# A change to a kernel

A Trainium2 kernel in raw Bass. Each change is traced through the code before it is run; then its result is given, and at the end why.

## The inputs

From the reference program:

~~~python
D_MODEL = 1024
BATCH = 1
SEQ = 256
DEPTH = 1
EPS = 1e-6
CONV_WIDTH = D_MODEL
CONV_K = 3
GDN_HEADS = 8
GDN_DK = 128
GDN_DV = 128
GDN_CONV_K = 4
GDN_CHUNK = 64
GDN_QK = GDN_HEADS * GDN_DK
GDN_VW = GDN_HEADS * GDN_DV
D_FF = 256 * ((8 * D_MODEL // 3 + 255) // 256)
FFN_CONV_K = 3
IN_SPLITS = (CONV_WIDTH, CONV_WIDTH, CONV_WIDTH, GDN_QK, GDN_QK, GDN_VW, GDN_VW, GDN_HEADS, GDN_HEADS, D_MODEL, D_MODEL)
IN_WIDTH = sum(IN_SPLITS)
N_HEADS_A = 8
HEAD_DIM_A = 64
ROPE_DIM_A = HEAD_DIM_A // 4
NOPE_DIM_A = HEAD_DIM_A - ROPE_DIM_A
KV_RANK = 128
IDX_HEADS = 8
IDX_DIM = 32
IDX_ROPE_DIM = IDX_DIM // 4
TOPK_MAX = 256
N_HEADS_B = 8
HEAD_DIM_B = 64
WIDTH_A = N_HEADS_A * HEAD_DIM_A
WIDTH_B = N_HEADS_B * HEAD_DIM_B
MIX_WIDTH = WIDTH_A + WIDTH_B
Q_BLOCK = 128
ROPE_THETA = 500000.0
PEER_HEADS = 8
N_KEYS = 128
N_EXPERTS = N_KEYS * N_KEYS
PEER_KEY_DIM = 128
PEER_TOPK = 16
PEER_CHUNK = 128
IN_COLS = sum(IN_SIZES)
_drawn_inputs = setup_inputs
def setup_inputs(seed=0):
    out = dict(first_inputs(seed))
    for name, value in second_inputs(seed + 1).items():
        if name != "x":
            out[name + "_2"] = value
    return out
def setup_inputs(seed=0):
    import zlib
    import numpy as np
    out = dict(_drawn_inputs(seed))
    spreads = {}
    factors = {'gdn_norm_g': 5.913,
     'norm_ffn_g': 3.335,
     'g_mix_2': 2.732,
     'g_kv_2': 7.882,
     'g_out_a_2': 8.0,
     'g_out_b_2': 8.0,
     'g_ffn_2': 5.813}
    for name, (base, spread) in spreads.items():
        noise = np.random.default_rng([zlib.crc32(name.encode()), seed]).standard_normal(out[name].shape)
        drawn = base * np.exp(spread * noise) if base else spread * noise
        out[name] = jnp.asarray(drawn.astype(out[name].dtype))
    for name, factor in factors.items():
        out[name] = (out[name] * factor).astype(out[name].dtype)
    return out
~~~

## The kernel

This version passes the check below. Parts that the changes do not touch are left out, as marked.

~~~python
from contextlib import ExitStack
import numpy as np
import concourse.bass as bass
from concourse import mybir
F32 = mybir.dt.float32
U32 = mybir.dt.uint32
I32 = mybir.dt.int32
ALU = mybir.AluOpType
ACT = mybir.ActivationFunctionType
AX = mybir.AxisListType
P = 128
S = 256
NT = S // P
D = 1024
KT = D // P
# ... lines 16 to 24 left out
FT = FF // P
BANK = 512
# ... lines 27 to 30 left out
C_ID, C_ONE = 0, P
# ... lines 32 to 69 left out
VT = -(-VROWS // P)
# ... lines 71 to 81 left out
UPS = FT // 2
INPUTS = """x norm_mix_g w_in conv_a_w gdn_conv_w gdn_A_log gdn_dt_bias gdn_norm_g w_a_out w_b_out w_o norm_ffn_g
w_up ffn_conv_w w_down norm_final_g c_2 positions_2 w_ada_2 b_ada_2 g_mix_2 w_in_2 g_kv_2 w_uk_2 w_uv_2 b_forget_2
g_out_a_2 g_out_b_2 w_out_2 g_ffn_2 w_peer_q_2 peer_keys1_2 peer_keys2_2 g_final_2""".split()
SEMAPHORES = """const_in const_rest vec_first vec_in rt0_done row_in eps_done vt_ready vt_done rt_done xn_done tr_done hTa hTd pair_ready silu_done
ab_ready ab_dve ab_act gates_done gt_ready gt_done sq_done sum_ready sqrt_done qk_done rows_out rows_in row_done qd_done
# ... lines 88 to 94 stand in the diff
class Chain:
    def __init__(self, eng, sem):
        self.eng, self.sem, self.n = eng, sem, 0
    def __call__(self, ins):
        ins.then_inc(self.sem, 1)
# ... lines 100 to 106 stand in the diff
def att_tick(step):
    return 30 + 5 * step
def att_heads(pr):
    return (4 * (pr % 2) + pr // 2, 4 * (pr % 2) + pr // 2 + 2)
def pair_table():
# ... lines 112 to 116 left out
    turns = [len(range(b, PAIR0, 4)) for b in range(4)]
    table, wide, at = {}, 4, PAIR0
# ... lines 119 to 125 left out
        at += 1
    return table
PAIR = pair_table()
# ... lines 129 to 135 stand in the diff
    free, table, held, known = list(range(SLOTS)), [], {}, SLOTS
    for g in range(SETS):
        for j in range(JOIN.get(g, 0)):
# ... lines 139 to 142 left out
        turn, before = held.get(i, (0, None))
# ... lines 144 to 147 left out
def weight_blocks(A):
# ... lines 149 to 151 left out
    count = {}
    def add(name, src, k, n, signal, by):
        count[signal] = count.get(signal, 0) + by
        out.append((name, src, k, n, signal, count[signal]))
    def inp(name, half):
        c = at[name] + half * BANK
        add(name, w_in[:, :, c:c + BANK], KT, BANK, "pair_ready", 2)
    for name in ("q", "k", "v"):
        inp(name, 0), inp(name, 1)
    add("ab", w_in[:, :, 7168:7184], KT, 16, "ab_ready", 1)
# ... lines 162 to 167 left out
    for name, w in (("wa", "w_a_out"), ("wb", "w_b_out"), ("wo", "w_o")):
        for half in range(2):
            src = A[w][0].rearrange("(k p) n -> p k n", p=P)[:, :, half * BANK:(half + 1) * BANK]
            add(name, src, KT, BANK, *(("wo_ready", 3 if half == 0 else 1) if name == "wo" else ("pair_ready", 2)))
    up = A["w_up"][0].rearrange("(k p) (g n) -> p k g n", p=P, g=2)
    down = A["w_down"][0].rearrange("(k p) n -> p k n", p=P)
    for m in range(UPS):
        if m in (0, UPS - 1):
            count["pair_ready"] += 9 if m else 4
        add("up", up[:, :, :, 2 * P * m:2 * P * (m + 1)], KT, 4 * P, "pair_ready", 2)
        if m % 2 == 0 and m >= 2:
            add("down", down[:, 2 * m - 4:2 * m, :], 4, D, "down_ready", 2)
    add("down", down[:, FT - 2:FT, :], 2, D, "down_ready", 0)
    w2 = A["w_in_2"][0].rearrange("(k p) n -> p k n", p=P)
    def until(name, src, n, signal, count):
        out.append((name, src, KT, n, signal, count))
# ... lines 184 to 195 left out
PIECE_FROM += [(w, c, 256) for w in ("w_out_2", "w_peer_q_2") for c in range(0, D, 256)]
# ... lines 197 to 203 left out
PIECE_DONE = [("piece_used", 1)] + [("pair_ready", PAIR[n][0] + 1) for n in ("tok1", "qb1a", "qb1b", "kb1a", "kb1b")] + [
# ... lines 205 to 207 left out
def program(nc, A, out):
    ctx = ExitStack()
    with ctx:
# ... lines 211 to 215 left out
        vec = sb("vec", [P, VT * P])
        x = sb("x", [P, NT, D])
        xc = sb("xc", [P, D + NT * D])
# ... lines 219 to 229 left out
        first_slot = sb("first_slot", [P, 2 * D])
        psum = ctx.enter_context(nc.psum_tensor("psum", [P, 8 * BANK], F32))
        bank = [psum[:, i * BANK:(i + 1) * BANK] for i in range(8)]
        h2 = [psum[:, 4 * BANK:6 * BANK], psum[:, 2 * BANK:4 * BANK]]
        early = xc[:, 0:E_END]
        xn = xc[:, D:].rearrange("p (t d) -> p t d", t=NT)
        ident = cst[:, C_ID:C_ID + P]
        ones = cst[:, C_ONE:C_ONE + P]
        def region(kb, n):
            return arena[:, kb * 256:kb * 256 + n]
# ... lines 240 to 246 left out
        kept = nc.dram_tensor("rows_kept", (H, 2, S), F32).ap()
# ... lines 248 to 252 left out
        DT, LT, X, XT, Vb = (heads16(62 + 8 * i) for i in range(5))
# ... lines 254 to 264 left out
        sg = region(30, 1024).rearrange("p (r u s) -> p r u s", r=2, u=2)
        nfg = region(90, D)
        ada = [region(34 + 16 * i, 4096).rearrange("p (k n) -> p k n", k=KT) for i in range(2)]
        acc = region(66, 6 * D)
# ... lines 269 to 274 stand in the diff
        vb = region(12, NT * BANK).rearrange("p (t n) -> p t n", t=NT)
        ikT = region(16, S)
        iqT = region(17, 2 * P).rearrange("p (b s) -> p b s", b=2)
        latT, latn = region(18, 2 * P)[:, 0:P], region(18, 2 * P)[:, P:2 * P]
# ... lines 279 to 301 left out
        gffn, gfin, keys = region(82, D), region(82, D), region(86, P)
# ... lines 303 to 319 left out
        spare = region(28, D)
# ... lines 321 to 326 left out
        bank_free = [sem(f"bank_free{i}") for i in range(4)]
# ... lines 328 to 347 left out
        def emptied(eng, name):
            _, b, turn = PAIR[name]
            eng.wait_ge(bank_free[b], turn + 1)
        def empties(name):
            return bank_free[PAIR[name][1]]
        def vcol(name, i):
            c = VEC[name][0] + i
            return vec[:, c:c + 1]
        block = ctx.enter_context(nc.Block())
        @block.sync
        def _(sp):
            for t in range(NT):
                sp.dma_start(x[:, t, :], A["x"][0, t * P:(t + 1) * P, :]).then_inc(x0_in[t], 16)
            sp.dma_start(cst[:, 0:C_NEG], A["consts"][:, 0:C_NEG]).then_inc(s["const_in"], 16)
            def vector_rows(pieces, signal):
                for name, row, m, r0 in pieces:
# ... lines 364 to 366 left out
                    if len(flat.shape) == 1:
                        flat = flat.unsqueeze(0)
                    src = flat.rearrange("a (r c) -> (a r) c", c=P)
                    t, r = divmod(row, P)
                    sp.dma_start(vrow[r:r + m, t, :], src[r0:r0 + m, :]).then_inc(s[signal], 16)
# ... lines 372 to 374 left out
            for i, (name, src, k, cols, _, _) in enumerate(blocks):
                if i >= NS:
                    sp.wait_ge(s[blocks[i - NS][4]], blocks[i - NS][5])
                if i == 12:
                    sp.wait_ge(s["gates_done"], 1)
                    sp.dma_start(kept[:, :, :], small[:, 4:6, :]).then_inc(s["rows_out"], 16)
                    sp.wait_ge(s["rows_out"], 16)
                    sp.dma_start(region(94, 16 * S), kept.rearrange("h g s -> (h g s)").partition_broadcast(P)).then_inc(s["rows_in"], 16)
                if name == "ab":
                    for g in range(2):
                        sp.dma_start(ab[:, :, 32 * g:32 * g + H], src[:, :, g * H:(g + 1) * H]).then_inc(w_in[i % NS], 16)
                elif name == "up":
                    for g in range(2):
                        half = slot(i)[:, :, g * 2 * P:(g + 1) * 2 * P]
                        sp.dma_start(half, src[:, :, g, :]).then_inc(w_in[i % NS], 16)
                else:
                    sp.dma_start(slot(i), src).then_inc(w_in[i % NS], 16)
                if i == 1:
                    vector_rows(VEC_PIECES[VEC_FIRST:], "vec_in")
                    for j, par in enumerate(("gdn_A_log", "gdn_dt_bias")):
                        sp.dma_start(gate_par[:, j:j + 1], A[par].rearrange("a h -> h a")).then_inc(s["vec_in"], 16)
                    sp.dma_start(gate_par[:, 3:4], A["b_forget_2"].rearrange("a h -> h a")).then_inc(s["vec_in"], 16)
                    sp.dma_start(posi[:, :], A["positions_2"][0].rearrange("(t p) -> p t", p=P),
                                 allow_slow_non_contiguous=True).then_inc(s["vec_in"], 16)
                if i == 2:
                    sp.dma_start(cst[:, C_NEG:], A["consts"][:, C_NEG:C_END]).then_inc(s["const_rest"], 16)
                    sp.dma_start(early, A["consts"][:, C_END:]).then_inc(s["const_rest"], 16)
                if name == "up":
                    ups += 1
                    for j in ADA_AT.get(ups - 2, ()):
                        if j >= 2:
                            sp.wait_ge(s["ada_used"], j - 1)
                        sp.dma_start(ada[j % 2], w_ada[:, :, j * BANK:(j + 1) * BANK]).then_inc(ada_in[j % 2], 16)
                if name == "tok":
                    sp.wait_ge(s["wuk_zero"], 1)
# ... lines 410 to 416 stand in the diff
                    sp.wait_ge(s["ada_used"], 12)
                    for j in range(2):
                        sp.dma_start(piece_land(j), pieces[j]).then_inc(p_in[j % 2], 16)
                if name == "wo" and blocks[i - 1][0] == "wo":
                    sp.wait_ge(s["mix_done"], 4)
                    sp.dma_start(nfg, A["norm_final_g"].partition_broadcast(P)).then_inc(s["row_in"], 16)
            for j in range(2, len(pieces)):
                signal, count = PIECE_DONE[j - 2]
                sp.wait_ge(s[signal], count)
                sp.dma_start(piece_land(j), pieces[j]).then_inc(p_in[j % 2], 16)
            sp.wait_ge(s["eid_done"], H)
            sp.dma_start(gfin, A["g_final_2"].partition_broadcast(P)).then_inc(s["fin_row_in"], 16)
            sp.wait_ge(s["final_done"], 1)
            sp.dma_start(out[0, 0:P, :], x[:, 0, :]).then_inc(s["out_done"], 16)
            for half in range(2):
                sp.wait_ge(s["final_done"], 2 + half)
                c = slice(half * BANK, (half + 1) * BANK)
                sp.dma_start(out[0, P:S, c], x[:, 1, c]).then_inc(s["out_done"], 16)
            sp.wait_ge(s["out_done"], 48)
        @block.tensor
        def _(pe):
# ... lines 438 to 440 left out
            def wide(i, act):
                weights(i)
                for half in range(2):
                    p = pairs[0]
                    if p >= 4:
                        pe.wait_ge(bank_free[p % 4], p // 4)
# ... lines 447 to 453 left out
            def claim():
                p = pairs[0]
                if p >= 4:
                    pe.wait_ge(bank_free[p % 4], p // 4)
# ... lines 458 to 473 stand in the diff
                    p = claim()
                    for j in range(4):
                        mm = nc.tensor.transpose(bank[p % 4][:, j * P:(j + 1) * P], xn[:, t, (4 * b + j) * P:(4 * b + j + 1) * P], ident)
                    mm.then_inc(s["pair_ready"], 1)
            def wide_by_tile(i, act, first):
                for t in range(NT):
                    if t:
                        turn_tile(1)
                    for b in range(2):
                        pe.wait_ge(bank_free[(first + 2 * t + b) % 4], first // 4 + 1)
# ... lines 484 to 497 left out
            nc.tensor.transpose(bank[0][:, 0:P], vrow[:, 0, :], ident).then_inc(s["vt_ready"], 1)
            for t in range(NT):
                pe.wait_ge(s["xn_done"], t + 1)
                for b in range(4):
                    for j in range(2):
                        k = 2 * b + j
                        mm = nc.tensor.transpose(bank[4 + b][:, (2 * j + t) * P:(2 * j + t + 1) * P], xn[:, t, k * P:(k + 1) * P], ident)
# ... lines 505 to 590 left out
            for b in range(4):
                pe.wait_ge(bank_free[b], 9)
# ... lines 593 to 641 left out
            for b in range(4):
                nc.tensor.matmul(bank[4 + b][:, :], ones, sq[:, b * BANK:(b + 1) * BANK],
# ... lines 644 to 661 left out
            for m in range(UPS):
# ... lines 663 to 668 left out
                downs = [m - 2, m - 1] if m % 2 == 0 and 2 <= m < UPS - 1 else []
                for step in downs:
# ... lines 671 to 680 left out
                                                      start=f == 0, stop=f == FT - 1)
                        if t == NT - 1:
                            mm.then_inc(s["down_ready"], 1)
# ... lines 684 to 691 stand in the diff
            at = {"tok": i, "qb": i + 1, "kb": i + 2, "qa": i + 3, "vb": i + 4, "wout": i + 5, "wpq": i + 7}
            assert i + 9 == len(blocks)
            tiles_of = [slice(t * P, (t + 1) * P) for t in range(NT)]
            def claim_bank(name):
# ... lines 696 to 698 left out
                pe.wait_ge(bank_free[b], turn)
# ... lines 700 to 703 left out
            def turn(name, t, k0, rows_done):
                pe.wait_ge(s["xn_done"], rows_done)
                o = claim_bank(name)
                for j in range(4):
                    mm = nc.tensor.transpose(o[:, j * P:(j + 1) * P], xn[:, t, (k0 + j) * P:(k0 + j + 1) * P], ident)
# ... lines 709 to 742 left out
            def forget(t):
                o = claim_bank(f"fb{t}")
                pe.wait_ge(s["small_in"], 48)
# ... lines 746 to 748 left out
            def index_rows(t):
                pe.wait_ge(s["lat_done"], t + 1)
# ... lines 751 to 762 left out
            def queries_a(t):
                pe.wait_ge(s["rope_done"], 3 * t + 3)
# ... lines 765 to 778 left out
                nc.tensor.matmul(o[:, :], latT, wuv, start=True, stop=True).then_inc(s["pair_ready"], 1)
# ... lines 780 to 808 left out
            def mixed(t, unit):
                br, pr = unit < 4, unit % 4
                if unit == 0:
# ... lines 812 to 814 left out
                    else:
                        for b in (2, 3):
                            pe.wait_ge(bank_free[b], max(v[2] for v in PAIR.values() if v[1] == b) + 1)
# ... lines 818 to 887 left out
            pe.wait_ge(s["ffg_in"], 48)
            o = claim_bank("key")
            nc.tensor.transpose(o[:, 0:P], keys, ident).then_inc(s["pair_ready"], 1)
# ... lines 891 to 959 left out
                    nc.tensor.matmul(o[:, 0:P], qpT[r, h, :], keysT[r, :], start=True, stop=True).then_inc(s["pair_ready"], 1)
# ... lines 961 to 1027 left out
        def _(act):
            chain = Chain(act, s["act_chain"])
            A_ = nc.scalar.activation
            def first_stats():
                A_(stat[:, 4:5], eps[:, 0:1], ACT.Sqrt)
                for t in range(NT):
# ... lines 1034 to 1036 left out
                    A_(stat[:, 4 + t:5 + t], stat[:, t:t + 1], ACT.Sqrt, scale=1.0 / D, bias=eps[:, 0:1]).then_inc(s["rt_done" if t else "rt0_done"], 1)
            def tile_stats(t, ready, each=2):
# ... lines 1039 to 1041 left out
                A_(stat[:, 4 + t:5 + t], stat[:, t:t + 1], ACT.Sqrt, scale=1.0 / D, bias=eps[:, 0:1]).then_inc(s["rt_done"], 1)
            def norm_evac(n, scale, bias=None):
                for b in range(2):
                    act.wait_ge(s["tr_done"], 4 * n + b + 1)
                    for f in range(2):
                        k = 2 * b + f
                        src = bank[4 + b][:, f * S:(f + 1) * S]
                        if bias is None:
                            A_(hT[:, k, :], src, ACT.Copy, scale=scale(k)).then_inc(s["hTa"], 1)
# ... lines 1051 to 1056 left out
            for p in range(12):
                act.wait_ge(bank_free[p % 4], p // 4 + 1)
# ... lines 1059 to 1064 left out
            def evac(p, dst, f, func):
                A_(dst[:, f:f + 2, :], pair(p), func).then_inc(bank_free[p % 4], 1)
            act.wait_ge(s["angle_done"], 1)
            A_(trig[:, 3, :], trig[:, 0, :], ACT.Sin).then_inc(s["sin_done"], 1)
# ... lines 1069 to 1087 left out
            for p in range(16, 18):
                evac(p, ya, 2 * (p - 16), ACT.Copy)
# ... lines 1090 to 1092 left out
            for b in range(4):
                act.wait_ge(s["row_done"], b + 1)
                part = DT.rearrange("p (t h) c -> p t h c", t=NT)[:, :, 2 * b:2 * b + 2, :]
                A_(part, part, ACT.Exp).then_inc(s["dexp_done"], 1)
            for p in range(22, 24):
                evac(p, ya, 4 + 2 * (p - 22), ACT.Copy)
            for p in range(28, 36):
                evac(p, sga if p < 32 else sgb, 2 * ((p - 28) % 4), ACT.Sigmoid)
                if p == 29:
                    for g in range(4):
                        act.wait_ge(s["xx_ready"], g + 1)
                        A_(X[:, 4 * g:4 * g + 4, :], bank[4 + g][:, :], ACT.Copy).then_inc(s["x_done"], 1)
            for lv in range(LEVELS - LEVEL0):
                for g in range(4):
                    act.wait_ge(s["lq_ready"], 4 * lv + g + 1)
                    A_(Qs[:, 4 * g:4 * g + 4, :], bank[4 + g][:, :], ACT.Copy).then_inc(s["lq_used"], 1)
            for g in range(4):
                act.wait_ge(s["u_ready"], g + 1)
                A_(u[:, 4 * g:4 * g + 4, :], bank[4 + g][:, :], ACT.Copy).then_inc(s["u_done"], 1)
            for g in range(2):
                act.wait_ge(s["w_ready"], g + 1)
                A_(wT[:, 4 * g:4 * g + 4, :], bank[g][:, :], ACT.Copy).then_inc(s["w_done"], 1)
            for g in range(2):
                act.wait_ge(s["s1_ready"], g + 1)
                A_(S1[:, 4 * g:4 * g + 4, :], bank[2 + g][:, :], ACT.Copy).then_inc(s["s1_done"], 1)
            for n in range(4):
# ... lines 1119 to 1121 left out
                A_(oT[:, 4 * g:4 * g + 4, t * P:(t + 1) * P], src, ACT.Copy).then_inc(s["o_done"], 1)
# ... lines 1123 to 1128 left out
            for t in range(NT):
                tile_stats(t, "x1_done")
                act.wait_ge(s["pair_ready"], NORM0 + 2 * t + 1)
                for k in range(4):
                    ins = A_(hT[:, k, t * P:(t + 1) * P], bank[2 * t][:, k * P:(k + 1) * P], ACT.Copy, scale=vcol("norm_ffn_g", k))
# ... lines 1134 to 1144 stand in the diff
                A_(sg[:, m % 2, :, :], raw2[:, (2 * m) % 4, :, :], ACT.Silu).then_inc(s["up_silu"], 1)
            def turn_evac(name, t, scale, bias=None):
                act.wait_ge(s["pair_ready"], filled(name))
                for k in range(4):
                    src = bank_of(name)[:, k * P:(k + 1) * P]
                    dst = hT[:, (4 if name == f"mb{t}" else 0) + k, t * P:(t + 1) * P]
                    if bias is None:
                        ins = A_(dst, src, ACT.Copy, scale=scale(k))
# ... lines 1153 to 1156 left out
            def copy_bank(name, dst, cols, scale=1.0, func=ACT.Copy, first=0, free=True):
# ... lines 1158 to 1166 left out
            def mod_scale(k):
                return modc[:, 1, k:k + 1]
            def mod_shift(k):
                return modc[:, 0, k:k + 1]
            def latent_stats(t):
# ... lines 1172 to 1174 left out
                A_(stat[:, 10 + t:11 + t], stat[:, 8 + t:9 + t], ACT.Sqrt, scale=1.0 / P, bias=eps[:, 0:1]).then_inc(s["lat_rt"], 1)
            def forget(t):
                c = slice(t * P, (t + 1) * P)
# ... lines 1178 to 1189 left out
            def exps(t, unit):
                br, pr = int(unit < 4), unit % 4
                emptied(act, f"lg{t}{unit}")
                for f, h in enumerate(att_heads(pr)):
                    part = lgs[t][:, unit % (4, 2)[t], f, :]
                    c = (2 * br + t) * H + h
                    m = 2 * (UNITS * t + unit) + f
                    A_(part, part, ACT.Exp, scale=-1.0, bias=amax[:, m:m + 1], accum_out=ssum[:, c:c + 1]).then_inc(s["exp_done"], 1)
            def copy_turned(t, unit):
# ... lines 1199 to 1202 left out
                A_(pTs[t][:, unit % ring, :], bank_of(f"pT{t}{unit}")[:, 0:2 * (t + 1) * P], ACT.Copy).then_inc(empties(f"pT{t}{unit}"), 1)
# ... lines 1204 to 1210 left out
            def copy_rows(t):
                act.wait_ge(s["xn_done"], 10 + 4 * t)
                A_(h2[t], xn[:, t, :], ACT.Copy).then_inc(s["h2_done"], 1)
# ... lines 1214 to 1354 left out
            A_(stat[:, 5:6], amax[:, 2:3], ACT.Sqrt, scale=1.0 / D, bias=amax[:, 3:4]).then_inc(s["rt_done"], 1)
        @block.vector
        def _(dve):
# ... lines 1358 to 1365 left out
            def norm_evac(n, scale, bias=None):
                for b in range(2, 4):
                    dve.wait_ge(s["tr_done"], 4 * n + b + 1)
                    for f in range(2):
                        k = 2 * b + f
                        V.tensor_scalar(hT[:, k, :], bank[4 + b][:, f * S:(f + 1) * S], scale(k),
                                        bias(k) if bias else None, ALU.mult,
                                        ALU.add if bias else ALU.bypass).then_inc(s["hTd"], 1)
# ... lines 1374 to 1397 left out
            V.tensor_copy(vec[:, 0:P], bank[0][:, 0:P]).then_inc(s["vt_done"], 1)
            dve.wait_ge(s["vt_done"], 1)
            norm_evac(0, lambda k: vcol("norm_mix_g", k))
            for p in range(12):
# ... lines 1402 to 1405 left out
                if p == 3:
                    dve.wait_ge(s["vt_ready"], 2)
                    V.tensor_copy(vec[:, P:VROWS], bank[4][:, P:VROWS]).then_inc(s["vt_done"], 1)
# ... lines 1409 to 1434 left out
            V.tensor_scalar(trig[:, 0, :], trig[:, 0, :], 3.1415925, -3.1415925, ALU.min, ALU.max).then_inc(s["angle_done"], 1)
# ... lines 1436 to 1466 left out
            def convolved(p, half):
                for i in range(2):
                    src = pair(p + i)
                    part = ya[:, 4 * half + 2 * i:4 * half + 2 * i + 2, :]
                    dve.wait_ge(bank_free[(p + i - 2) % 4], (p + i - 2) // 4 + 1)
                    chain.wait()
                    V.tensor_tensor(t1, src, part, ALU.mult).then_inc(bank_free[(p + i) % 4], 1)
                    dve.wait_ge(bank_free[(p + i) % 4], (p + i) // 4 + 1)
                    f = 4 * half + 2 * i
                    conv(part, t1, 3, "conv_a_w", (f, f + 1), 8, None)
            def gated_by(p, half):
                chain.wait()
                for i in range(2):
                    src = pair(p + 2 + i)
                    part = ya[:, 4 * half + 2 * i:4 * half + 2 * i + 2, :]
                    V.tensor_tensor(part, src, part, ALU.mult).then_inc(bank_free[(p + 2 + i) % 4], 1)
# ... lines 1483 to 1542 left out
            for a in range(4):
                own = slice(32 * a, 32 * a + 32)
                V.scalar_tensor_tensor(out=Lblk[own], in0=LT[own, :, 32 * a + BLK:32 * a + 2 * BLK], scalar=cst[own, C_HALF + 1:C_HALF + 2],
                                       in1=Lblk[own], op0=ALU.mult, op1=ALU.add).then_inc(s["blk_done"], 1)
# ... lines 1547 to 1554 left out
            for n in range(8):
# ... lines 1556 to 1565 left out
                V.tensor_tensor(dst, src, scale.unsqueeze(2).to_broadcast([P, 4, P]), ALU.mult).then_inc(s["tok_done"], 1)
# ... lines 1567 to 1589 left out
            for b in range(4):
                dve.wait_ge(s["osqrt_done"], b + 1)
                c = slice(b * BANK, (b + 1) * BANK)
# ... lines 1593 to 1598 left out
            for p in range(36, 40):
                part = sga[:, 2 * (p - 36):2 * (p - 36) + 2, :]
                V.tensor_tensor(part, pair(p), part, ALU.mult).then_inc(bank_free[p % 4], 1)
            for p in range(40, 44):
                c = slice(2 * (p - 40), 2 * (p - 40) + 2)
                V.tensor_tensor(sgb[:, c, :], pair(p), sgb[:, c, :], ALU.mult).then_inc(bank_free[p % 4], 1)
                dve.wait_ge(bank_free[p % 4], p // 4 + 1)
                V.tensor_tensor(sgb[:, c, :], sgb[:, c, :], sga[:, c, :], ALU.add).then_inc(s["mix_done"], 1)
# ... lines 1607 to 1610 left out
            def add_to_x(t, ready, count, done):
                for n in range(2):
                    dve.wait_ge(s[ready], count(n))
                    c = slice(n * BANK, (n + 1) * BANK)
                    V.tensor_tensor(x[:, t, c], x[:, t, c], bank[4 + 2 * n + t][:, :], ALU.add).then_inc(s[done], 1)
            for t in range(NT):
# ... lines 1617 to 1624 left out
                ins.then_inc(bank_free[2 * t + 1], 1)
            for m in range(UPS):
                for g in range(2):
# ... lines 1628 to 1631 left out
                    conv(raw2[:, (2 * m + g) % 4, :, :], src, 3, "ffn_conv_w", (g * FT + 2 * m, g * FT + 2 * m + 1), 2 * FT,
                         bank_free[p % 4])
                for j in ADA_AT.get(m, ()):
                    dve.wait_ge(s["c_done"], 1)
                    dve.wait_ge(s["acc_in"], 16)
                    dve.wait_ge(ada_in[j % 2], 16 * (j // 2 + 1))
                    part = acc[:, j * BANK:(j + 1) * BANK]
                    for k in range(KT):
                        ins = V.scalar_tensor_tensor(out=part, in0=ada[j % 2][:, k, :], scalar=csil[:, k:k + 1], in1=part,
                                                     op0=ALU.mult, op1=ALU.add)
                        if k == KT - 1:
                            ins.then_inc(s["ada_used"], 1)
# ... lines 1644 to 1656 stand in the diff
                    dve.wait_ge(s["row_in"], 16)
                inverse_root(t, 4 + 2 * t)
                dve.wait_ge(s["x2_done"], 2 * t + 2)
# ... lines 1660 to 1664 left out
            def turn_evac(name, t):
                dve.wait_ge(s["pair_ready"], filled(name))
                for k in range(4, KT):
                    ins = V.tensor_scalar(hT[:, k, t * P:(t + 1) * P], bank_of(name)[:, (k - 4) * P:(k - 3) * P],
                                          modc[:, 1, k:k + 1], modc[:, 0, k:k + 1], ALU.mult, ALU.add)
# ... lines 1670 to 1672 left out
            def rotate(t, buf, heads, half, at):
                x1, x2 = buf[:, :, 0:half], buf[:, :, half:2 * half]
                shape = [P, heads, half]
                sin = tri[:, t, at:at + half].unsqueeze(1).to_broadcast(shape)
                cos = tri[:, t, 12 + at:12 + at + half].unsqueeze(1).to_broadcast(shape)
# ... lines 1678 to 1683 left out
                V.tensor_tensor(x2, tmp[2], tmp[3], ALU.add).then_inc(s["rope_done"], 1)
            def rotate_tok(t):
                emptied(dve, f"tok{t}")
                rotate(t, tokp[:, 144:432].rearrange("p (h n) -> p h n", n=IDX), H + 1, IROPE // 2, 8)
                dve.wait_ge(s["rope_done"], 3 * t + 1)
                rotate(t, tokp[:, P:P + ROPE].unsqueeze(1), 1, ROPE // 2, 0)
                dve.wait_ge(s["rope_done"], 3 * t + 2)
                chain(V.tensor_copy(krp[:, :, 0:ROPE], tokp[:, P:P + ROPE].unsqueeze(1).to_broadcast([P, 2, ROPE])))
                chain(V.tensor_copy(ikrep.rearrange("p (r n) -> p r n", r=4), tokp[:, 400:432].unsqueeze(1).to_broadcast([P, 4, IDX])))
                chain(V.tensor_scalar(iws[:, t, :], tokp[:, 432:440], H ** -0.5, None, ALU.mult))
                dve.wait_ge(s["lat_rt"], t + 1)
                chain(V.reciprocal(stat[:, 12 + t:13 + t], stat[:, 10 + t:11 + t]))
                chain.wait()
                V.tensor_scalar(latn, tokp[:, 0:P], stat[:, 12 + t:13 + t], None, ALU.mult).then_inc(s["lat_done"], 1)
# ... lines 1698 to 1700 left out
            def forget_logits(t):
                c = slice(t * P, (t + 1) * P)
                dve.wait_ge(s["pair_ready"], filled(f"fb{t}"))
                V.tensor_scalar(small[:, 0, c], bank_of(f"fb{t}")[0:H, 0:P], gate_par[:, 3:4], -1.0, ALU.add,
# ... lines 1705 to 1709 left out
            def forget_sums(t):
                c = slice(t * P, (t + 1) * P)
                dve.wait_ge(s["fb_act"], t + 1)
                chain(V.scalar_tensor_tensor(out=small[:, 3, c], in0=small[:, 0, c], scalar=0.0, in1=small[:, 1, c],
                                             op0=ALU.max, op1=ALU.add))
                chain.wait()
                V.tensor_tensor_scan(small[:, 4, c], ones[0:H, :], small[:, 3, c], 0.0 if t == 0 else small[:, 4, P - 1:P],
                                     ALU.mult, ALU.add).then_inc(s["cum_done"], 1)
            def index_sum(t, j):
                n = (t + 1) * P
                emptied(dve, f"sc{t}{'abcd'[j]}")
                part = score[:, 0:n]
# ... lines 1722 to 1739 left out
            def take_round(t):
                part = work[:, 0:(t + 1) * P]
# ... lines 1742 to 1773 left out
            def branch_norm(t, br):
# ... lines 1775 to 1779 left out
                part = xn[:, t, br * BANK:(br + 1) * BANK]
                V.tensor_scalar(part, part, stat[:, 24 + c:25 + c], None, ALU.mult).then_inc(s["xn_done"], 1)
            def gain_evac(t):
                name, c = f"ma{t}", VEC["g_out_a_2"][0]
                dve.wait_ge(s["pair_ready"], filled(name))
                V.tensor_tensor(hT[:, 0:4, t * P:(t + 1) * P], bank_of(name)[:, :].rearrange("p (k c) -> p k c", k=4),
                                vec[:, c:c + 4].unsqueeze(2).to_broadcast([P, 4, P]), ALU.mult).then_inc(empties(name), 1)
            def gated_add(t, ready, counts, gate, done, banks):
                for n in range(2):
# ... lines 1789 to 1792 left out
                    V.tensor_tensor(x[:, t, c], x[:, t, c], gated[:, n, :], ALU.add).then_inc(s[done], 1)
            def peer_rows(t):
                dve.wait_ge(s["x3_done"], 2 * t + 2)
                inverse_root(t, 8 + t)
                for n in range(2):
# ... lines 1798 to 1801 left out
                    V.tensor_tensor(xn[:, t, c], xn[:, t, c], modb[:, 1, c], ALU.add).then_inc(s["xn_done"], 1)
# ... lines 1803 to 1807 left out
            def route(head, step):
# ... lines 1809 to 1877 left out
                if step == 15:
                    chain.wait()
                    chain(V.scalar_tensor_tensor(out=pick[:, 0, 0:PK], in0=pick[:, 0, 0:PK], scalar=float(P), in1=pick[:, 1, 0:PK],
                                                 op0=ALU.mult, op1=ALU.add))
# ... lines 1882 to 1884 left out
            def softmax_sum(head, step):
                t, h = divmod(head, H)
                mine = gsoft[:, t, h * PK:(h + 1) * PK]
                if step == 0:
                    dve.wait_ge(s["soft_done"], head + 1)
                    chain(V.tensor_reduce(stat[:, 32 + h:33 + h], mine, AX.X, ALU.add))
# ... lines 1891 to 1896 left out
            def finish(t):
                dve.wait_ge(s["x_final"], 2 * t + 2)
                inverse_root(t, 10 + t)
                dve.wait_ge(s["fin_row_in"], 16)
# ... lines 1901 to 1903 left out
            def until(tick):
                while dotted[0] < min(tick, SETS):
# ... lines 1906 to 1928 left out
                    V.tensor_tensor_reduce(gring[slot_of][:, 0:D], h2[t], gring[slot_of][:, 0:D], 1.0, 0.0, ALU.mult, ALU.add,
# ... lines 1930 to 1933 left out
            dve.wait_ge(s["act_done"], UPS)
            chain(V.memset(krp[:, :, :], 0.0))
            dve.wait_ge(s["sin_done"], 1)
# ... lines 1937 to 1943 stand in the diff
            for j in range(4):
                index_sum(0, j)
            mask_scores(0)
# ... lines 1947 to 1954 left out
            for _ in range(3):
                take_round(0)
            mask_taken(0)
# ... lines 1958 to 1963 stand in the diff
            branch_norm(0, 1)
            branch_rows(0, 0)
            turn_evac("h1b", 1)
# ... lines 1967 to 2020 left out
            for n in range(2):
                c = slice(n * BANK, (n + 1) * BANK)
                if n:
                    dve.wait_ge(s["pe_used"], SETS)
                chain(V.tensor_tensor(gated[:, n, :], bank[n][:, :], modb[:, 3, c], ALU.mult))
                chain.wait()
                V.tensor_tensor(x[:, 1, c], x[:, 1, c], gated[:, n, :], ALU.add).then_inc(s["x_final"], 1)
            dve.wait_ge(s["x_final"], 4)
            inverse_root(1, 11)
            dve.wait_ge(s["fin_row_in"], 16)
            for n in range(2):
                c = slice(n * BANK, (n + 1) * BANK)
# ... lines 2033 to 2035 left out
        def _(pool):
# ... lines 2037 to 2044 left out
            rows_of = ident.rearrange("p (b r) -> p r b", r=BLK).unsqueeze(3).to_broadcast([P, BLK, P // BLK, BLK])
            G.tensor_tensor(same_row.rearrange("p r (b i) -> p r b i", i=BLK), rows_of, rows_of, ALU.mult).then_inc(s["pick_done"], 1)
            for lv in range(LEVELS - LEVEL0):
                off = early[:, E_OFF + lv * P:E_OFF + (lv + 1) * P].unsqueeze(1).to_broadcast([P, 4, P])
# ... lines 2049 to 2058 left out
            G.memset(acc, 0.0).then_inc(s["acc_zero"], 1)
            pool.wait_ge(s["acc_zero"], 1)
            pool.dma_start(acc[0:1, :], A["b_ada_2"]).then_inc(s["acc_in"], 16)
            for m in range(UPS):
                p = up_pair(m, 1)
                pool.wait_ge(s["up_silu"], m + 1)
# ... lines 2065 to 2070 stand in the diff
                    pool.wait_ge(s["pe_used"], n - DIAGS + 1)
                if c % PK == 0:
                    pool.wait_ge(s["norm_done"], n // PK + 1)
                pool.wait_ge(s["gelu_done"], n + 1)
                G.tensor_scalar(diag[:, n % DIAGS, :], ident, wgt[:, t, c:c + 1], gsoft[:, t, c:c + 1], ALU.mult,
# ... lines 2076 to 2105 left out
def kernel(**inputs):
# ... lines 2107 to 2110 left out
    for name in INPUTS:
        a = np.ascontiguousarray(inputs[name])
        arrays[f"in_{name}"] = a
        args[name] = nc.dram_tensor(f"in_{name}", a.shape, mybir.dt.from_np(a.dtype), kind="ExternalInput").ap()
    both = np.concatenate([inputs["peer_u_2"][0], inputs["peer_v_2"][0]], axis=1)
    arrays["peer_uv"] = both
    args["peer_uv"] = nc.dram_tensor("peer_uv", both.shape, mybir.dt.from_np(both.dtype), kind="ExternalInput").ap()
    for j, rows in enumerate(piece_rows(inputs)):
        arrays[f"piece{j}"] = rows
        args[f"piece{j}"] = nc.dram_tensor(f"piece{j}", rows.shape, mybir.dt.from_np(rows.dtype), kind="ExternalInput").ap()
    arrays["consts"] = constant_table()
    args["consts"] = nc.dram_tensor("consts", (P, C_END + E_END), F32, kind="ExternalInput").ap()
    out = nc.dram_tensor("out", (1, S, D), F32, kind="ExternalOutput").ap()
    program(nc, args, out)
    return run(nc, [arrays], core_ids=[0]).results[0]["out"]
~~~

## The check

Each version is built for the chip and then run in the instruction-level simulator with its race detector on. The run must end, and the outputs must be finite and agree with the reference within bounds. A version can fail by a data race, a semaphore race, a deadlock, NaN or inf, wrong values, a read of memory that it has not written, or a refusal by the build. The simulator fills memory that was never written with NaN and refuses most reads of bytes that still belong to an earlier tile.

## Change 1, to the kernel above

~~~diff
--- before.py
+++ after.py
@@ -88,7 +88,7 @@
 dexp_done eg_done tok_ready tok_done kk_ready kk_done pick_done blk_done sub_ready sub_used xt_done xx_ready loff_done lq_ready lq_used ld_ready x_done u_ready u_done w_ready
 w_done s1_ready s1_done ws_ready vn_done o_ready o_done osq_done osum_ready osqrt_done y_done mix_done wo_ready x1_done
 up_silu act_done down_ready x2_done fin_done out_done dve_chain act_chain pool_chain
-c_done acc_zero acc_in ada_used small_in ffg_in fin_row_in angle_done sin_done lat_rt lat_done rope_done
+c_done acc_zero acc_in ada_used pick_ready mod_part mod_copied mod_turned mod_rows mod_out mod_in small_in ffg_in fin_row_in angle_done sin_done lat_rt lat_done rope_done
 score_used fb_dve fb_act cum_done lg_done exp_done pv_ready orow_done oss_done piece_used
 wout_ready x3_done best_done soft_done eid_done gelu_done dot_done
 wuk_zero norm_done diag_done pe_used half_done x_final final_done h2_done""".split()
@@ -100,7 +100,7 @@
         self.n += 1
     def wait(self):
         self.eng.wait_ge(self.sem, self.n)
-PAIR0 = 79
+PAIR0 = 71
 UNITS = 8
 STEPS = 17
 T_TURN, T_WOUT, T_QUERY = 77, 78, 94
@@ -129,7 +129,7 @@
 NORM0 = 44
 MOD0 = 48 + 2 * (UPS - 1)
 def up_pair(m, g):
-    return 48 + 2 * m + g + (9 if m == UPS - 1 else 0)
+    return 48 + 2 * m + g + (1 if m == UPS - 1 else 0)
 ADA_AT = {1: [0], 2: [1, 2], 3: [3], 4: [4, 5], 5: [6], 6: [7, 8], 7: [9], 8: [10, 11]}
 JOIN = {SLOTS: 1, 88: 3, 118: 2}
 def slot_table():
@@ -269,6 +269,10 @@
         csil = sb("csil", [P, KT])
         modc = sb("modc", [P, 2, KT])
         modb = region(34, 4 * D).rearrange("p (m n) -> p m n", m=4)
+        mod_kept = nc.dram_tensor("mod_kept", (4 * D // 32, 32), F32).ap()
+        mod_flip = [region(94 + 2 * i, BANK) for i in range(2)]
+        mod_sums, mod_all = region(98, 256)[:, 0:192], region(99, 256)[:, 0:192]
+        mod_pick, mod_small = region(100, P), region(101, 128)
         ka = region(0, 4 * S).rearrange("p (f s) -> p f s", f=4)
         kb = region(4, 4 * S).rearrange("p (f s) -> p f s", f=4)
         va = region(8, NT * BANK).rearrange("p (t n) -> p t n", t=NT)
@@ -410,7 +414,7 @@
                     sp.dma_start(wuk[:, :, ROPE:], A["w_uk_2"][0]).then_inc(s["small_in"], 16)
                     sp.dma_start(wuv, A["w_uv_2"][0].rearrange("r h n -> r (h n)")).then_inc(s["small_in"], 16)
                     sp.dma_start(fbw[:, :, :], A["w_in_2"][0].rearrange("(k p) n -> p k n", p=P)[:, :, 2488:2496]).then_inc(s["small_in"], 16)
-                    sp.wait_ge(s["pair_ready"], MOD0 + 9)
+                    sp.wait_ge(s["mod_part"], 12)
                     sp.dma_start(gffn, A["g_ffn_2"][0].partition_broadcast(P)).then_inc(s["ffg_in"], 16)
                     for n, key in enumerate(("peer_keys1_2", "peer_keys2_2")):
                         sp.dma_start(keys[:, n * 64:(n + 1) * 64], A[key][0]).then_inc(s["ffg_in"], 16)
@@ -458,16 +462,10 @@
                 pairs[0] += 1
                 return p
             def modulation():
-                for r in range(8):
-                    p = claim()
-                    c = 2 * D + r * BANK
-                    nc.tensor.matmul(bank[p % 4][:, :], ones, acc[:, c:c + BANK], start=True,
-                                     stop=True).then_inc(s["pair_ready"], 1)
                 p = claim()
-                for f in range(2 * KT):
-                    mm = nc.tensor.matmul(bank[p % 4][:, f:f + 1], acc[:, f * P:(f + 1) * P], ones[:, 0:1],
-                                          start=True, stop=True)
-                mm.then_inc(s["pair_ready"], 1)
+                nc.tensor.matmul(bank[p % 4][:, 0:192], mod_pick, mod_sums, start=True, stop=True).then_inc(s["pair_ready"], 1)
+            def modulation_rows():
+                nc.tensor.transpose(bank[MOD0 % 4][:, 256:288], mod_all[0:32, 64:192], ident[0:32, 0:32]).then_inc(s["mod_turned"], 1)
             def turn_tile(t):
                 pe.wait_ge(s["xn_done"], 3 + t)
                 for b in range(2):
@@ -684,8 +682,12 @@
                     if step != m - 2:
                         i += 1
                 if m == UPS - 2:
-                    pe.wait_ge(s["ada_used"], 12)
+                    pe.wait_ge(s["pick_ready"], 1)
+                    pe.wait_ge(s["mod_part"], 12)
                     modulation()
+                if m == UPS - 1:
+                    pe.wait_ge(s["mod_copied"], 1)
+                    modulation_rows()
             downs_at = i
             i += 2
             assert blocks[i][0] == "tok" and pairs[0] == PAIR0
@@ -1134,11 +1136,6 @@
                 ins.then_inc(bank_free[2 * t], 1)
             A_(csil[:, :], vec[:, VEC["c_2"][0]:VEC["c_2"][0] + KT], ACT.Silu).then_inc(s["c_done"], 1)
             for m in range(UPS):
-                if m == UPS - 1:
-                    for r in range(8):
-                        src = bank[(MOD0 + r) % 4][:, :]
-                        act.wait_ge(s["pair_ready"], MOD0 + r + 1)
-                        A_(modb[:, r // 2, (r % 2) * BANK:(r % 2 + 1) * BANK], src, ACT.Copy).then_inc(bank_free[(MOD0 + r) % 4], 1)
                 act.wait_ge(bank_free[up_pair(m, 0) % 4], up_pair(m, 0) // 4 + 1)
                 if m >= 2:
                     act.wait_ge(s["act_done"], m - 1)
@@ -1644,13 +1641,33 @@
                         else:
                             chain(ins)
                             chain.wait()
+                    dve.wait_ge(s["ada_used"], j + 1)
+                    chain(V.transpose(mod_flip[j % 2], part))
+                    chain.wait()
+                    V.tensor_reduce(mod_sums[:, 16 * j:16 * (j + 1)], mod_flip[j % 2].rearrange("p (b r) -> p b r", r=32),
+                                    AX.X, ALU.add).then_inc(s["mod_part"], 1)
+                if m == 0:
+                    chain(V.tensor_reduce(mod_small[:, 0:32], ident.rearrange("p (g r) -> p r g", r=32), AX.X, ALU.add))
+                    chain.wait()
+                    V.tensor_copy(mod_pick.rearrange("p (g r) -> p g r", r=32),
+                                  mod_small[:, 0:32].unsqueeze(1).to_broadcast([P, 4, 32])).then_inc(s["pick_ready"], 1)
                 if m == UPS - 2:
-                    dve.wait_ge(s["pair_ready"], MOD0 + 9)
-                    src = bank[(MOD0 + 8) % 4]
-                    chain(V.tensor_copy(modc[:, 0, :], src[:, 0:KT]))
+                    dve.wait_ge(s["pair_ready"], MOD0 + 1)
+                    V.tensor_copy(mod_all, bank[MOD0 % 4][:, 0:192]).then_inc(s["mod_copied"], 1)
+                    dve.wait_ge(s["mod_copied"], 1)
+                    for g in range(4):
+                        r = slice(32 * g, 32 * g + 32)
+                        chain(V.tensor_copy(modc[r, :, :].rearrange("p m k -> p (m k)"),
+                                            mod_all[r, 0:64].rearrange("p (q g) -> p q g", g=4)[:, :, g]))
+                    chain.wait()
                     c = VEC["g_mix_2"][0]
-                    V.scalar_tensor_tensor(out=modc[:, 1, :], in0=src[:, KT:2 * KT], scalar=1.0, in1=vec[:, c:c + KT],
-                                           op0=ALU.add, op1=ALU.mult).then_inc(bank_free[(MOD0 + 8) % 4], 1)
+                    chain(V.scalar_tensor_tensor(out=modc[:, 1, :], in0=modc[:, 1, :], scalar=1.0, in1=vec[:, c:c + KT],
+                                                 op0=ALU.add, op1=ALU.mult))
+                    chain.wait()
+            dve.wait_ge(s["mod_turned"], 1)
+            V.tensor_copy(mod_small[:, 32:64], bank[MOD0 % 4][:, 256:288]).then_inc(s["mod_rows"], 1)
+            dve.wait_ge(s["mod_rows"], 1)
+            dve.sem_inc(bank_free[MOD0 % 4], 1)
             def finish_block(t):
                 add_to_x(t, "down_ready", lambda n: 9 + t, "x2_done")
                 if t == 0:
@@ -1937,7 +1954,6 @@
             rotate_tok(0)
             forget_logits(0)
             dve.wait_ge(s["ffg_in"], 48)
-            chain(V.scalar_tensor_tensor(out=modb[:, 2, :], in0=modb[:, 2, :], scalar=1.0, in1=gffn, op0=ALU.add, op1=ALU.mult))
             dve.wait_ge(s["pair_ready"], filled("key"))
             V.tensor_copy(keysT[:, :], bank_of("key")[:, 0:P]).then_inc(empties("key"), 1)
             forget_sums(0)
@@ -1958,6 +1974,8 @@
             mask_logits(0, 3)
             mask_logits(0, 4)
             mask_logits(0, 5)
+            dve.wait_ge(s["mod_in"], 16)
+            chain(V.scalar_tensor_tensor(out=modb[:, 2, :], in0=modb[:, 2, :], scalar=1.0, in1=gffn, op0=ALU.add, op1=ALU.mult))
             branch_rows(0, 1)
             mask_logits(0, 6)
             mask_logits(0, 7)
@@ -2065,6 +2083,10 @@
                 pool.wait_ge(bank_free[p % 4], p // 4 + 1)
                 G.tensor_tensor(act_ffn[:, 2 * m:2 * m + 2, :], sg[:, m % 2, :, :], raw2[:, (2 * m + 1) % 4, :, :],
                                 ALU.mult).then_inc(s["act_done"], 1)
+            pool.wait_ge(s["mod_rows"], 1)
+            pool.dma_start(mod_kept[:, :], mod_small[:, 32:64]).then_inc(s["mod_out"], 16)
+            pool.wait_ge(s["mod_out"], 16)
+            pool.dma_start(modb.rearrange("p m n -> p (m n)"), mod_kept.rearrange("b r -> (b r)").partition_broadcast(P)).then_inc(s["mod_in"], 16)
             def expert_diagonal(n):
                 t, c = divmod(n, P)
                 if n >= DIAGS:
~~~

### Trace

1. Hunks, in order.
- The semaphore list gains pick_ready, mod_part, mod_copied, mod_turned, mod_rows, mod_out and mod_in.
- `PAIR0` goes from 79 to 71, and the last `up_pair` offset from 9 to 1.
- New buffers: DRAM `mod_kept`, `mod_flip` at 94..98, `mod_sums` at 98, `mod_all` at 99, `mod_pick` at 100, `mod_small` at 101.
- SP: the gate before `gffn` becomes mod_part 12.
- PE: nine modulation pairs become one matmul, plus a transpose into the same bank.
- PE: the call site waits pick_ready and mod_part, then mod_copied at the last m.
- ACT: the eight copies into `modb` are gone.
- DVE: a transpose and reduction per j, a pick matrix, a copy to `mod_all`, copies to `modc`, and a hand-made increment of `bank_free[0]`.
- DVE: the `modb[:, 2]` gain moves later, behind mod_in.
- Pool: two DMAs, through `mod_kept`, into `modb`.

2. Pair numbers. D_FF is 256 * 11 = 2816, so FT = 22 and UPS = 11. MOD0 = 48 + 20 = 68. Formerly pairs 68..76 were modulation, 77 and 78 the last up, and PAIR0 was 79. Now 68 is modulation, `up_pair(10, g)` is 69 and 70, and PAIR0 is 71. `pairs[0] == PAIR0` holds at the assert. Bank 0 has range(0, 71, 4), which is 18 turns, and bank 3 has 17. These agree with one another.

3. Arithmetic of the sums. The 32x32 block transpose gives flip[32a+c, 32b+r] = part[32a+r, 32b+c]. The reduction over r puts the sum of group a in `mod_sums[32a+c, 16j+b]`. j = 0 fills columns 0..15, j = 5 fills 80..95, j = 11 fills 176..191, so all 192 are written. `mod_small[:, 0:32]` is 1 where p % 32 == r, and `mod_pick` repeats it four times. The matmul yields out[m, n] = mod[32n + m % 32] on every partition. That is the full sum.

4. `modc`. For p = 32g+r, entry (m, k) is mod[1024m + 128k + p], whose column is 4(8m+k)+g. The view `"p (q g) -> p q g"` at g picks exactly that. Input and output start in the same quadrant. The 1.0 + scale step follows after `chain.wait()`.

5. Rows. `mod_all[0:32, 64:192]` is [32, 128], turned to [128, 32]: out[b, r] = mod[2048 + 32b + r]. `mod_kept` is (128, 32), so the flattened row is the 4D values in order. Values are right here too.

6. Does the second write into bank 0 meet a reader? PE waits mod_copied 1 before the transpose, and DVE's read carries that increment. DVE reads 256:288 only after mod_turned. The bank is released by `dve.sem_inc(bank_free[MOD0 % 4], 1)` after `dve.wait_ge(s["mod_rows"], 1)`, so the sequencer increment does not run ahead of the copy. Pair 72 needs 18 on bank_free[0], which this supplies. Ordered.

7. Does `gffn` at 82..86 overwrite live `acc` (66..90)? Each transpose of `part` is chained and waited before its reduction increments mod_part, so 12 covers all reads of `acc`. PE no longer reads `acc`. Closed by `sp.wait_ge(s["mod_part"], 12)`.

8. `modb` at 34..50 lies over `ada[0]`. The Pool DMA waits mod_rows, which DVE raises after every ada step. The DRAM round trip waits mod_out 16, the full DMA count. DVE waits mod_in 16 before the gain. Any other tenants of 94..102 during the FFN stand in omitted lines, so nothing printed decides that overlap.

9. Who else counts pair_ready? Nine signals became one, so every threshold past 68 must drop by 8. `PAIR`-based thresholds follow PAIR0. `weight_blocks` does not use PAIR for the up blocks. It keeps its own tally:
`if m in (0, UPS - 1): count["pair_ready"] += 9 if m else 4`.
No hunk touches this line. By hand: 44 before the FFN, +4 at m = 0 gives 48, and that block ends at 50. Block m = 5 ends at 60 and m = 9 at 68. At m = 10 the tally adds 9, then 2, giving 79. The tensor program has raised only 71 when that block is consumed.

10. Is the 79 used? SP runs `sp.wait_ge(s[blocks[i - NS][4]], blocks[i - NS][5])` for every i >= NS. Call the m = 10 up block u. After it come down (u+1), down (u+2), tok (u+3), qb (u+4), kb, qa, vb, two wout and two wpq, eleven in all. Any NS up to 11 makes some load wait for 79.

11. The value of NS is in omitted lines. A full slot is KT*BANK fp32, 16 KiB. The arena reaches at least 110 KiB (`region(94, 16 * S)`), `x` is 8, `xc` 12, `first_slot` 8 and `hT` 8, or 146 KiB before constants and other buffers. The Trainium skill's SBUF page gives about 208 KiB usable, so separate full slots number about three. Slots lying inside the arena could change this, which the print does not show.

12. NS = 3. The tok load waits for pair_ready 79. After pair 70 the possible pairs without tok weights are turns of normalised tiles, at most two per tile, so 75 at the highest. The forget product waits `small_in` 48, issued by SP only inside the tok iteration, after this wait. The key transpose waits `ffg_in` 48, also issued there. So 79 cannot arrive: PE waits for tok weights, SP waits for PE, and DVE and ACT wait behind them.

13. NS = 2. The gated load is the last down block. Without it the down sums, x2, xn and any further turn do not come. The counter stays at 71.

14. NS = 4. The qb load is gated. Eight further pairs would have to be filled without qb weights: two turns, tok, forget, key and some index pairs. The printed order does not settle whether that happens, so of these three values only here is an escape possible. The old figure, 79, was exact in the passing version, which shows the tally was meant to equal the consumption point.

15. Is there another hang? DVE at m = 9 waits pair_ready 69, PE's modulation waits mod_part 12 (done by m = 8) and pick_ready (m = 0), and the last-m transpose waits mod_copied from m = 9. Pool waits mod_rows after its own loop. No cycle there.

16. Weighing: the arithmetic, bank 0 reuse and the `modb` round trip hold on the printed lines. The stale `9 if m else 4` leaves SP waiting for a count eight too high, with the weights those eight pairs need behind the wait. The forecast is a hang shortly after the last FFN up block, with some doubt over the unseen NS.

Verdict before the run: it deadlocks (chance of passing: 7 in 100).

### Result

The version deadlocked.

~~~text
DeadlockException: Deadlock detected!
simulate(): machine quiescent with 49 timeline(s) still parked — deadlock:
  core 0 I-195: parked on SemWait { wait: SyncWait { sync_type: semaphore, id: 114, ant_name: Some("pair_ready"), wait_mode: sem_ge_imm, wait_value: Some(79), wait_reg: None }, receive_overhead_ns: 0 }
  core 0 I-2071: parked on SemWait { wait: SyncWait { sync_type: semaphore, id: 221, ant_name: Some("w_in0"), wait_mode: sem_ge_imm, wait_value: Some(336), wait_reg: None }, receive_overhead_ns: 29 }
  core 0 I-4242: parked on SemWait { wait: SyncWait { sync_type: semaphore, id: 114, ant_name: Some("pair_ready"), wait_mode: sem_ge_imm, wait_value: Some(74), wait_reg: None }, receive_overhead_ns: 8 }
[cut]
~~~

## Trying a fix

Step 9 found it: I-195's `pair_ready` wait for 79 equals the stale tally, eight above 71. I-2071 on `w_in0` is likely the starved tensor wait, and I-4242's 74 its follower; the message is cut. The tally must add 1, matching `up_pair`.

~~~diff
--- before.py
+++ after.py
@@ -174,5 +174,5 @@
     for m in range(UPS):
         if m in (0, UPS - 1):
-            count["pair_ready"] += 9 if m else 4
+            count["pair_ready"] += 1 if m else 4
         add("up", up[:, :, :, 2 * P * m:2 * P * (m + 1)], KT, 4 * P, "pair_ready", 2)
         if m % 2 == 0 and m >= 2:
~~~

The last up block now gives 68 + 1 + 2 = 71, which the tensor program reaches without any later weights, so the load is released exactly after that block's last matmul. The patch takes no space. The risk left is what the hang hid: tenants of 94 to 102 in left-out lines, readers of `modb` ahead of `mod_in`, and thresholds not printed. These weigh less than the arithmetic that agrees. Chance of passing: 83 in 100.

The patched version passed the check.

The run confirms that the tally alone held the kernel: with that one line changed, the check passes; the patched version was not run on a chip. The patch cures the fault and gives up nothing of the change. The try's readings of I-2071 and I-4242 rest on left-out lines and stay likely only. The pass shows that no left-out tenant of 94 to 102 or early reader of `modb` fails the check.

## Why change 1 failed

The deciding rule comes from the code: a wait for at least a count can end only if that many increments occur while the loads behind the wait are withheld. Before the change the literal 9 matched the nine modulation signals, so the tally equalled the consumption point of the last up block. A chip would hang too, since the same semaphore waits are in the program (not run).

The trace in hindsight. Step 9 decided it, and step 10 ties the tally to SP's slot wait.

Step 11 estimated NS from buffers partly left out, and steps 12 to 14 branch on that guess. The message shows a wait parked on the stale count, so the escape left open for NS = 4 in step 14 did not happen. Neither the message nor the run prints NS.

To carry over. When a change removes or adds increments of a counting semaphore, recompute every place that predicts its value, including hand-kept tallies that gate buffer reuse on another engine, and compare each with the producer's count at that point.
